# A change to a kernel

A Trainium2 kernel in raw Bass. Each change is traced through the code before it is run; then its result is given, and at the end why.

## The inputs

From the reference program:

~~~python
D_MODEL = 1024
BATCH = 1
SEQ = 512
DEPTH = 1
HEAD_DIM = 64
N_FOX_HEADS = 8
N_SB_HEADS = 8
FOX_WIDTH = N_FOX_HEADS * HEAD_DIM
SB_WIDTH = N_SB_HEADS * HEAD_DIM
MIX_WIDTH = FOX_WIDTH + SB_WIDTH
IN_COLS = 3 * FOX_WIDTH + 3 * SB_WIDTH + N_FOX_HEADS
Q_BLOCK = 128
N_MEM = 256
N_MEM_HEADS = 4
MEM_HEAD_DIM = D_MODEL // N_MEM_HEADS
D_FF = ((8 * D_MODEL // 3 + 255) // 256) * 256
CONV_WIDTH = 3
EPS = 1e-6
DEPTH_2 = 2
CHUNK = 64
N_A = DEPTH_2 // 2
N_B = DEPTH_2 - N_A
GMLP_BLOCK = 128
GATE_DIM = 2 * D_MODEL
A_GROUPS = 8
A_GROUP_DIM = GATE_DIM // A_GROUPS
B_HEADS = 8
QK_NOPE = 128
QK_ROPE = 64
V_HEAD = 128
Q_LORA = 384
KV_LORA = 256
ROPE_THETA = 10000.0
D_FF_2 = 4 * D_MODEL
_drawn_inputs = setup_inputs
def setup_inputs(seed=0):
    out = dict(first_inputs(seed))
    for name, value in second_inputs(seed + 1).items():
        if name != "x":
            out[name + "_2"] = value
    return out
def setup_inputs(seed=0):
    import zlib
    import numpy as np
    out = dict(_drawn_inputs(seed))
    spreads = {}
    factors = {'fox_out_g': 4.748,
     'sb_out_g': 4.637,
     'xattn_norm_g': 8.0,
     'mem_norm_g': 8.0,
     'ffn_norm_g': 4.35,
     'conv_b': 4.477,
     'a_ln_v_g_2': 4.817,
     'a_ln_v_b_2': 8.0,
     'b_q_norm_g_2': 8.0,
     'kv_src_norm_g_2': 4.44,
     'kv_a_norm_g_2': 3.653}
    for name, (base, spread) in spreads.items():
        noise = np.random.default_rng([zlib.crc32(name.encode()), seed]).standard_normal(out[name].shape)
        drawn = base * np.exp(spread * noise) if base else spread * noise
        out[name] = __import__('jax').numpy.asarray(drawn.astype(out[name].dtype))
    for name, factor in factors.items():
        out[name] = (out[name] * factor).astype(out[name].dtype)
    return out
~~~

## The kernel

This version passes the check below. Parts that the changes do not touch are left out, as marked.

~~~python
from contextlib import ExitStack
import numpy as np
import concourse.bass as bass
from concourse import mybir
F32 = mybir.dt.float32
F32R = mybir.dt.float32r
I32 = mybir.dt.int32
ALU = mybir.AluOpType
ACT = mybir.ActivationFunctionType
AX = mybir.AxisListType
P = 128
S = 512
D = 1024
KT = D // P
TT = S // P
# ... lines 16 to 24 left out
NOPE, ROPE, VH = 128, 64, 128
# ... lines 26 to 33 left out
VECTORS = [
# ... lines 35 to 37 left out
    [("a_ln_v_g_2", 16), ("a_ln_v_b_2", 16), ("b_q_norm_g_2", 3), ("kv_src_norm_g_2", 8),
     ("kv_a_norm_g_2", 2), ("final_norm_g_2", 8)],
# ... lines 40 to 119 left out
def build(nc, w, out):
# ... lines 121 to 123 left out
    with ExitStack() as ctx:
        def sb(name, shape, dt=F32):
            return ctx.enter_context(nc.sbuf_tensor(name, shape, dt))
        def sem(name):
            return ctx.enter_context(nc.semaphore(name))
# ... lines 129 to 138 left out
        ones = sb("ones", [P, P])
# ... lines 140 to 152 left out
        x_stage, mem_stage = at(0, TT, D), at(14336, MT, D)
# ... lines 154 to 156 left out
        x_squares, mem_squares = at(4096, TT, D), at(10240, MT, D)
        sq, sq_normed = at(0, KT, S), at(4096, KT, S)
        fox_q, fox_k, fox_v = at(0, 8, S), at(4096, 8, S), at(8192, TT, S)
        sb_k, mixed = at(4096, 4, S), at(10240, TT, S)
        squared, row_stats = at(19456, S), at(19968, 80)
        mem_k, mem_v, sb_v = at(12288, KT, NMEM), at(6144, MT, D), at(14336, TT, S)
# ... lines 163 to 170 left out
        gm_v, gm_u = at(0, TT, GATE), at(8192, 16, S)
# ... lines 172 to 174 left out
        mla_q, mla_k, mla_v, mla_qr = at(0, 8, S), at(4096, 8, S), at(8192, TT, 1024), at(12288, 8, S)
# ... lines 176 to 178 left out
        y_final, out_stage = at(4096, KT, S), at(8192, TT, D)
        OUT_PIECES = [(half, t) for half in range(2) for t in range(TT)]
# ... lines 181 to 187 left out
        bank = [ctx.enter_context(nc.psum_tensor(f"bank{i}", [P, S], F32)) for i in range(8)]
        tile_bank, s_bank, pt_bank, o_bank = bank[0:4], bank[4:6], bank[6], bank[7]
        col_bank, stat_bank, f_bank = pt_bank, o_bank, s_bank[1]
# ... lines 191 to 204 left out
        consts = sem("consts")
        masks_ready = sem("masks_ready")
        mla_ones = sem("mla_ones")
        mla_masked = sem("mla_masked")
        w_loaded = [sem("w_loaded0"), sem("w_loaded1")]
        w_hi_done = sem("w_hi_done")
        w_split = sem("w_split")
        w_split_pool = sem("w_split_pool")
        tile_full = sem("tile_full")
        tile_taken = sem("tile_taken")
        vec_t = sem("vec_t")
        hi_done = sem("hi_done")
        h_ready = sem("h_ready")
        g_ready = sem("g_ready")
        sq_done = sem("sq_done")
        acc_ready = sem("acc_ready")
        stat_full = sem("stat_full")
        std_done = sem("std_done")
        diag_ready = sem("diag_ready")
        spread_full = sem("spread_full")
        rows_ready = sem("rows_ready")
        own = sem("own")
        act_own = sem("act_own")
        act_out = sem("act_out")
        t_made = sem("t_made")
        s_full = sem("s_full")
        s_max = sem("s_max")
        s_taken = sem("s_taken")
        p_ready = sem("p_ready")
        pt_full = sem("pt_full")
        pt_taken = sem("pt_taken")
        pv_done = sem("pv_done")
        o_taken = sem("o_taken")
        c_ready = sem("c_ready")
        c_loaded = sem("c_loaded")
# ... lines 240 to 245 stand in the diff
        out_scalar = sem("out_scalar")
        stored = sem("stored")
        def cols_view(t, slot):
            return t[:, slot, :].rearrange("p (k n) -> p k n", n=COLS)
        def rows_view(t, slot):
            return t[:, slot, :].rearrange("p (k n) -> p k n", k=2)
        def quarter_view(t, slot):
            return t[:, slot, :].rearrange("p (k n) -> p k n", k=4)
        def gain(name, i=0):
            c = COLUMN[name] + i
            return vec[:, c:c + 1]
        def out_banks(tiles):
            four = [tile_bank[(tiles + q) % 4] for q in range(4)]
            return four + [s_bank[0], s_bank[1], o_bank, four[0]]
        UNITS = [(h, i) for h in range(8) for i in range(TT)]
        BLOCKS = [(h, i) for i in range(TT) for h in range(HEADS)]
        KEYS_AT = [s for s in range(16) for _ in range(2)]
        SB_VALUES_AT = range(16, 32)
        MEM_VALUES_AT = [s for s in range(8) for _ in range(2)] + list(range(8, 24))
        TURN_AT = (4, 8)
        MIX_AT = range(26, 34)
        MEM_UNITS = [(h, i) for h in range(MEM_HEADS) for i in range(TT)]
        FOX_PIECES, SB_PIECES = (5, 6, 9, 10, 13, 14, 18, 20, 27, 28, 33, 34), (1, 2, 5, 6, 10, 12, 18, 20, 27, 29)
        MEM_PIECES, MLA_PIECES = (2, 3, 13, 14, 17, 18), (5, 6, 21, 22, 29, 30)
        GATED_HI = [g_hi[:, 0:4, :], h_hi[:, 0:4, :], h_hi[:, 4:8, :], g_hi[:, 0:4, :]]
        GATED_LO = [g_lo[:, 0:4, :], h_lo[:, 0:4, :], h_lo[:, 4:8, :], g_lo[:, 0:4, :]]
        GROUP = {"fox": HEADS, "sb": HEADS, "mem": 2, "mla": TT}
        def keys(kind, i):
            return NMEM if kind == "mem" else P * (i + 1)
        CHUNKS, ENDS, LOADS = [], [], []
        passed, loads = 0, [0, 0]
        stream, NOT_SHARED = weight_stream(w)
        for item in stream:
            passed += item[1]
            if item[0] != "tiles":
# ... lines 281 to 289 left out
        def split_piece(c, j):
            size, _, _, used = CHUNKS[c]
            at = slice(j * size // PIECES, (j + 1) * size // PIECES)
# ... lines 293 to 298 left out
        def _(sp):
# ... lines 300 to 314 left out
            for k in range(4):
# ... lines 316 to 318 left out
                cut = slice(512 * half, 512 * half + 512)
                sp.dma_start(out.rearrange("(t p) n -> p t n", p=P)[:, t:t + 2, cut], out_stage[:, t:t + 2, cut])\
# ... lines 321 to 323 left out
        def _(pool):
            def in_turn(n, ins):
                ins.then_inc(consts, 1)
# ... lines 327 to 329 left out
            in_turn(2, G.memset(ones[:], 1.0))
# ... lines 331 to 374 left out
        def _(pe):
            chunk, tile, h_n, g_n, stats = Count(), Count(), Count(), Count(), Count()
# ... lines 377 to 381 left out
            def next_bank():
                if tile.n >= 4:
                    pe.wait_ge(tile_taken, tile.n - 3)
                return tile_bank[tile.n % 4]
            def full(last):
                last.then_inc(tile_full, 1)
# ... lines 388 to 398 left out
            def h_tiles(n=KT, first=0, cut=slice(0, S)):
                return [(h_hi[:, first + k, cut], h_lo[:, first + k, cut]) for k in range(n)]
            def mem_tiles(cut=slice(0, NMEM)):
                views = [t[:].rearrange("p a b -> p (a b)").rearrange("p (k n) -> p k n", n=NMEM) for t in (g_hi, g_lo)]
                return [(views[0][:, k, cut], views[1][:, k, cut]) for k in range(KT)]
            def w_tiles(n, cut, view=cols_view):
                slot = chunk.n % 2
                return [(view(w_hi, slot)[:, k, cut], view(w_lo, slot)[:, k, cut]) for k in range(n)]
            def by_feature(tiles=2, moving=None, arrive=None, n_tokens=S, first=0, pair=False):
                wait_chunk()
                for j in range(first, tiles):
                    dst = next_bank()[:, 0:n_tokens]
                    full(split_sum(dst, w_tiles(KT, slice(P * j, P * j + P)), moving or h_tiles(),
# ... lines 412 to 414 left out
            def token_part(first, half, t, ks, arrive=None):
                if t == 0 and ks[0] == 0:
                    wait_chunk()
                if half == 0 and ks[0] == 0:
                    pe.wait_ge(tile_taken, first + t - 3)
                for k in ks:
                    if arrive is not None and t == 0:
                        pe.wait_ge(h_ready, arrive + 4 * half + k + 1)
                    (a_hi, a_lo), = h_tiles(1, 4 * half + k, slice(P * t, P * t + P))
                    b_hi, b_lo = w_tiles(4, slice(0, 512), quarter_view)[k]
                    dst = tile_bank[(first + t) % 4][:]
# ... lines 426 to 430 left out
                if t == TT - 1 and ks[-1] == 3:
                    chunk.n += 1
            def by_token(arrive=None, between=lambda: None, at_part=(0, TT - 1)):
                first = tile.n
                for half in range(2):
                    for t in range(TT):
# ... lines 437 to 439 left out
            def back(granule, tiles=range(KT), in_h=False):
# ... lines 441 to 451 left out
                for n in tiles:
                    dst = next_bank()
                    full(split_sum(dst[:], w_tiles(2, slice(P * n, P * n + P), rows_view), moving))
                if tiles[-1] == KT - 1:
                    chunk.n += 1
            def down():
# ... lines 458 to 460 left out
                for k in range(4):
                    pe.wait_ge(g_ready, g_n.n + k + 1)
                    for n in range(4):
                        if k == 0:
                            pe.wait_ge(tile_taken, first + n - 3)
                        last = split_sum(tile_bank[(first + n) % 4][:], w_tiles(4, slice(P * n, P * n + P), quarter_view),
# ... lines 467 to 472 left out
                for n in range(4):
                    dst = next_bank()
                    full(split_sum(dst[:], w_tiles(4, slice(P * n, P * n + P), quarter_view), moving))
                chunk.n += 1
            def stat(acc, tokens=S, by_col=False, bank=stat_bank):
                pe.wait_ge(acc_ready, stats.n + 1)
                if group.n:
                    pe.wait_ge(o_taken, group.n)
                if stats.n:
                    pe.wait_ge(std_done, stats.n)
                if bank is not None:
                    last = nc.tensor.matmul(bank[:, 0:tokens], ones[:], acc, start=True, stop=True)
                for t in range(tokens // P if by_col else 0):
                    last = nc.tensor.matmul(col_bank[:, t:t + 1], acc[:, P * t:P * t + P], ones[:, 0:1],
                                            start=True, stop=True)
                last.then_inc(stat_full, 1)
                stats.n += 1
            def attention(kind, units, scores, values, n_after=lambda s: None, v_tiles=0, late=lambda s: 0):
# ... lines 491 to 494 left out
                for s in range(n + 3):
                    if s < n:
                        u = first + s
                        if s == 0 or late(s - 1) != late(s):
                            pe.wait_ge(tile_taken, v_end - v_tiles - late(s))
# ... lines 500 to 503 left out
                    if 0 <= s - 3 < n:
# ... lines 505 to 507 left out
                        if s == 3 and v_tiles:
                            pe.wait_ge(tile_taken, v_end)
# ... lines 510 to 529 left out
            def several(ops):
                for j, (dst, a, b, first, last) in enumerate(ops):
                    ins = nc.tensor.matmul(dst, a, b, start=first, stop=last)
                return ins
            def keep_busy(n):
                for _ in range(n):
                    nc.tensor.matmul(tile_bank[3][:, 0:P], ones[:], ones[:], start=True, stop=True)
# ... lines 537 to 544 left out
            def spread(n, dst, src):
                pe.wait_ge(diag_ready, n)
                nc.tensor.matmul(dst, ones[:], src, start=True, stop=True).then_inc(spread_full, 1)
            def turn_x(n):
# ... lines 549 to 554 left out
                for t in range(TT):
# ... lines 556 to 564 left out
            def mem_keys(piece):
# ... lines 566 to 568 left out
                dst = next_bank()[:, 0:NMEM] if quarter == 0 else tile_bank[tile.n % 4][:, 0:NMEM]
                last = split_sum(dst, w_tiles(KT, slice(P * j, P * j + P)), mem_tiles(),
# ... lines 571 to 575 left out
            def mem_values_of(piece):
# ... lines 577 to 579 left out
                b = next_bank() if piece % 8 == 0 else tile_bank[tile.n % 4]
                last = split_sum(b[:, COLS * t:COLS * t + COLS], mem_tiles(slice(P * t, P * t + P)),
                                 w_tiles(KT, slice(0, COLS)), part=range(2 * quarter, 2 * quarter + 2))
# ... lines 583 to 585 left out
            def turn_mixed(n):
                b = next_bank()
                for t in range(TT):
# ... lines 589 to 601 left out
            def first_part(n, k):
# ... lines 603 to 606 left out
                cut = slice(P * n, P * n + P)
                stationary = [tuple(quarter_view(v, q // 4)[:, q % 4, cut] for v in (w_hi, w_lo)) for q in range(KT)]
                return split_sum(tile_bank[n][:], stationary, h_tiles(), part=range(k, k + 1))
# ... lines 610 to 624 left out
            spread(2, col_bank[:, 0:NMEM], diag_mem)
# ... lines 626 to 628 left out
            split_sum(f_bank[:], w_tiles(KT, slice(0, P)), h_tiles()).then_inc(f_full, 1)
# ... lines 630 to 641 left out
            def first_queries(ks):
                if ks[0] == 0:
                    wait_chunk()
                dst = next_bank() if ks[0] == 0 else tile_bank[tile.n % 4]
                last = split_sum(dst[:], w_tiles(KT, slice(0, P)), h_tiles(), part=ks)
# ... lines 647 to 674 left out
            def of_fox(half, piece):
                n, ks = piece // 2, range(2 * (piece % 2), 2 * (piece % 2) + 2)
                if piece == 0:
                    wait_chunk()
                    pe.wait_ge(tile_taken, fox_end)
                dst = next_bank() if piece % 2 == 0 else tile_bank[tile.n % 4]
                last = split_sum(dst[:], w_tiles(4, slice(P * n, P * n + P), quarter_view), h_tiles(4), part=ks)
# ... lines 682 to 696 left out
            for k in range(4):
                pe.wait_ge(tile_taken, sb_end - 3 + k)
                for n in range(4):
                    if k == 0:
                        pe.wait_ge(tile_taken, first + n - 3)
                    last = split_sum(tile_bank[(first + n) % 4][:], w_tiles(4, slice(P * n, P * n + P), quarter_view),
# ... lines 703 to 707 left out
            for n in range(4):
                dst = next_bank()
                full(split_sum(dst[:], w_tiles(4, slice(P * n, P * n + P), quarter_view), moving))
# ... lines 711 to 713 left out
            stat(sq[:, 0, :])
# ... lines 715 to 729 left out
            stat(sq[:, 0, :])
# ... lines 731 to 736 left out
            def two_stats():
                pe.wait_ge(acc_ready, stats.n + 2)
                pe.wait_ge(std_done, stats.n)
                for j, acc in enumerate((sq[:, 0, :], sq_normed[:, 0, :])):
                    for t in range(TT):
                        last = nc.tensor.matmul(col_bank[:, TT * j + t:TT * j + t + 1], acc[:, P * t:P * t + P],
                                                ones[:, 0:1], start=True, stop=True)
                last.then_inc(stat_full, 2)
                stats.n += 2
# ... lines 746 to 759 left out
            for half in range(2):
# ... lines 761 to 763 left out
                full(nc.tensor.matmul(b[:], ones[:], ws_t[:, 4 * half:4 * half + 4, :], start=True, stop=True))
# ... lines 765 to 768 left out
            def spatial(n):
                for c in range(4):
                    b = next_bank()
                    for t in range(TT):
# ... lines 773 to 775 left out
            def out_half(n, half):
                wait_chunk()
                for c in range(4):
                    dst = next_bank()
                    for k in range(4):
                        if half == 0 and c == 0:
                            pe.wait_ge(g_ready, g_n.n + k + 1)
                        last = split_sum(dst[:], w_tiles(4, slice(P * c, P * c + P), quarter_view),
# ... lines 784 to 797 left out
            def mlp():
                by_feature(arrive=h_n.n)
                h_n.n += KT
                stat(sq[:, 0, :])
# ... lines 802 to 810 left out
            stat(sq[:, 0, :])
# ... lines 812 to 814 left out
            stat(lat_sq[:, 0, :])
# ... lines 816 to 824 left out
            for p in range(4):
                wait_chunk()
                slot = chunk.n % 2
                views = [t[:, slot, 0:1152].rearrange("p (k n) -> p k n", n=384) for t in (w_hi, w_lo)]
                for j in (2, 0, 1):
                    dst = next_bank()
                    full(split_sum(dst[:], [(views[0][:, k, P * j:P * j + P], views[1][:, k, P * j:P * j + P])
                                            for k in range(3)], h_tiles(3)))
                chunk.n += 1
                halves_swapped(1 + p)
                if p == 1:
                    stat(lat_sq[:, 3, :], by_col=True, bank=None)
            spread(5, stat_bank[:], diag_kv)
            pe.wait_ge(h_ready, h_n.n + 2)
            h_n.n += 2
            for c in range(2):
                wait_chunk()
                for h in range(4):
                    dst = next_bank()
                    full(split_sum(dst[:], w_tiles(2, slice(256 * h, 256 * h + P), rows_view), h_tiles(2, 3)))
                slot = chunk.n % 2
                vals = [tuple(rows_view(t, slot)[:, k, :].rearrange("p (h n) -> p h n", n=256)[:, :, P:256]
                              for t in (w_hi, w_lo)) for k in range(2)]
                for t in range(TT):
                    dst = next_bank()
                    full(split_sum(dst[:].rearrange("p (h n) -> p h n", n=P),
                                   h_tiles(2, 3, slice(P * t, P * t + P)), vals))
                chunk.n += 1
            def mla_scores(h, i, dst):
                n = P * (i + 1)
                return several([(dst, mla_q[:, h, P * i:P * i + P], mla_k[:, h, 0:n], True, False),
                                (dst, mla_qr[:, h, P * i:P * i + P], rope_k[h % 2][:, 0:n], False, True)])
            def mla_values(h, i, pt):
                return several([(o_bank[:, P * i:P * i + P], mla_v[:, k, P * h:P * h + P],
                                 pt[:, P * k:P * k + P], k == 0, k == i) for k in range(i + 1)])
            attention("mla", UNITS, mla_scores, mla_values,
                      lambda s: back((s - 12) // 8, [(s - 12) % 8]) if s >= 12 else None, v_tiles=4)
# ... lines 862 to 874 stand in the diff
                    last = nc.tensor.transpose(out_banks(tile.n)[q][:, P * n:P * n + P],
                                               y_final[:, 4 * half + n, P * t:P * t + P], ident[:])
                last.then_inc(out_full, 1)
        @block.vector
        def _(dve):
            V = nc.vector
            tile, hi_n, g_n, mine, stats, acts, made = (Count() for _ in range(7))
            sq_n, unit, group = Count(), Count(), Count()
            def keep_order(ins):
                ins.then_inc(own, 1)
                mine.n += 1
            def settle():
                dve.wait_ge(own, mine.n)
            low_n = Count()
            def split_low(pieces=PIECES):
                for _ in range(pieces):
                    if low_n.n < PIECES * len(CHUNKS):
                        c, j = low_n.n // PIECES, low_n.n % PIECES
                        low_n.n += 1
                        if j == 0 or not SHARED[c]:
                            hi, lo, src = split_piece(c, j)
                            dve.wait_ge(w_hi_done, PIECES * c + j + 1)
                            V.tensor_tensor(lo, src, hi.bitcast(F32), ALU.subtract).then_inc(w_split, 1)
            def take(fn):
                dve.wait_ge(tile_full, tile.n + 1)
                b = tile_bank[tile.n % 4]
                fn(b).then_inc(tile_taken, 1)
                tile.n += 1
            def low_half(lo, hi, src, scale, ready):
                dve.wait_ge(hi_done, hi_n.n + 1)
                hi_n.n += 1
                if scale is None:
                    V.tensor_tensor(lo, src, hi.bitcast(F32), ALU.subtract).then_inc(ready, 1)
                else:
                    V.scalar_tensor_tensor(lo, src, scale, hi.bitcast(F32), ALU.mult, ALU.subtract).then_inc(ready, 1)
            def lo_h(n, name):
                g = mix0_gain[:, n:n + 1] if name == "final, mix0" else gain(name, n)
# ... lines 912 to 919 left out
            def sum_squares(s, n_tiles):
# ... lines 921 to 923 left out
                while n > 1:
                    m = n // 2
                    ins = V.tensor_tensor(s[:, 0:m, :], s[:, 0:m, :], s[:, n - m:n, :], ALU.add)
                    n -= m
                    if n > 1:
                        keep_order(ins)
                        settle()
                ins.then_inc(acc_ready, 1)
            def finish_rstd(row, col=None):
                stats.n += 1
                dve.wait_ge(std_done, stats.n)
# ... lines 935 to 938 left out
            def put_on_diagonal(dst, col, n=TT):
# ... lines 940 to 943 left out
            def back_tile(n):
                take(lambda b: V.tensor_tensor(x[:, n, :], b[:], x[:, n, :], ALU.add))
# ... lines 946 to 970 left out
            def attention(kind, units, out_group, between):
                n, per = len(units), GROUP[kind]
                first = unit.n
                for s in range(n + 4):
                    if 0 <= s - 2 < n:
# ... lines 976 to 982 left out
                        elif kind == "sb":
# ... lines 984 to 1027 left out
            for j, (col, dst, n) in enumerate(((rstd_col[:, 0:4], diag_x, TT), (rstd_col[:, 4:6], diag_mem, MT))):
# ... lines 1029 to 1042 left out
            def head_queries(rows, then):
                for n in range(4):
                    def two_heads(b):
                        for j in range(2):
                            r = slice(HD * j, HD * j + HD)
# ... lines 1048 to 1052 left out
            def fox_keys(then):
                for n in range(4):
                    def two_heads(b):
                        for j in range(2):
                            r = slice(HD * j, HD * j + HD)
# ... lines 1058 to 1069 left out
            head_queries(lambda r: slice(0, HD), lambda n: split_low() if n == 1 else None)
# ... lines 1071 to 1074 left out
            V.tensor_scalar(f_z[0:8, :], f_z[0:8, :], b_forget[0:8], None, ALU.add).then_inc(t_made, 1)
            made.n += 1
            m_hi, m_lo = (t[:].rearrange("p a b -> p (a b)").rearrange("p (k n) -> p k n", n=NMEM) for t in (g_hi, g_lo))
            def lows_of_mem(pair):
                for n in (2 * pair, 2 * pair + 1):
                    low_half(m_lo[:, n, :], m_hi[:, n, :], mem_t[:, n, :], gain("mem_norm_g", n), h_ready)
            def beside_keys(n):
# ... lines 1082 to 1087 left out
                if n == 0:
# ... lines 1089 to 1094 left out
                    V.tensor_tensor_scan(f_z[0:8, :], one_col[0:8].to_broadcast([8, S]), f_a[0:8, :], 0.0,
                                         ALU.mult, ALU.add).then_inc(c_ready, 1)
            fox_keys(beside_keys)
            lows_of_mem(3)
            for t in range(TT):
# ... lines 1100 to 1115 left out
            def normed():
# ... lines 1117 to 1120 left out
                for t in range(TT):
                    ins = V.tensor_scalar(mixed[:, t, :], mixed[:, t, :], mix_rs[:, t:t + 1], None, ALU.mult)
                ins.then_inc(t_made, 1)
                made.n += 1
            def take_mixed(hi, lo, name, n):
                dve.wait_ge(hi_done, hi_n.n + 1)
                hi_n.n += 1
                take(lambda b: V.scalar_tensor_tensor(lo[:, n, :], b[:], gain(name, n), hi[:, n, :].bitcast(F32),
                                                      ALU.mult, ALU.subtract))
            def beside_fox(s):
# ... lines 1131 to 1133 left out
                for t in range(TT):
# ... lines 1135 to 1165 left out
            sum_squares(sq, KT)
# ... lines 1167 to 1193 left out
            sum_squares(sq, KT)
# ... lines 1195 to 1201 left out
            def gated(pair):
                def w_col(name, j):
                    return gain(name, 2 * pair + (j % 2) + 22 * (j // 2))
                for j in range(4):
                    acts.n += 1
                    dve.wait_ge(act_out, acts.n)
                    keep_order(V.scalar_tensor_tensor(conv_y[:, j, :], conv_u[:, j, 1:S + 1], w_col("conv_w1", j),
                                                      conv_y[:, j, :], ALU.mult, ALU.add))
                for j in range(4):
                    dve.wait_ge(own, mine.n - 3 + j)
                    V.scalar_tensor_tensor(conv_y[:, j, :], conv_u[:, j, 0:S], w_col("conv_w0", j),
                                           conv_y[:, j, :], ALU.mult, ALU.add).then_inc(t_made, 1)
# ... lines 1214 to 1243 left out
            sum_squares(sq, KT)
# ... lines 1245 to 1247 left out
            keep_order(V.tensor_tensor(both, of_x, col_bank[:, TT:2 * TT], ALU.mult))
# ... lines 1249 to 1256 left out
            def gate_values(n):
                for t in range(TT):
# ... lines 1259 to 1266 left out
            dve.wait_ge(tile_taken, tile.n)
# ... lines 1268 to 1273 left out
            for t in range(TT):
# ... lines 1275 to 1289 left out
            for t in range(TT):
                ins = V.tensor_scalar(gm_v[:, t, :], gm_v[:, t, :], ln_mv[:, t, 0:1], ln_std[:, t:t + 1],
                                      ALU.subtract, ALU.mult)
                if t < TT - 1:
# ... lines 1294 to 1296 left out
            ins.then_inc(gm_ready, 1)
            for n in range(5, 14):
# ... lines 1299 to 1301 left out
                if n < 5 + KT:
                    V.scalar_tensor_tensor(x[:, n - 5, :], x[:, n - 5, :], gain("final_norm_g", n - 5),
                                           rstd[:, 0, :], ALU.mult, ALU.mult)
            def spatial_biases(n):
                for j in range(4):
                    keep_order(V.scalar_tensor_tensor(bias_of[j][:, 0, :], ws_sum[:, 2 * n + j // 2, :],
                                                      gain("a_ln_v_b_2", 4 * n + j), bs_all[:, 2 * n + j // 2, :],
                                                      ALU.mult, ALU.add))
                settle()
            def take_spatial(n):
                lows_done()
                for j in range(4):
                    take(lambda b: V.scalar_tensor_tensor(
                        t_four[:, j, :].rearrange("p (t n) -> p t n", n=P), b[:].rearrange("p (t n) -> p t n", n=P),
                        gain("a_ln_v_g_2", 4 * n + j), bias_of[j].to_broadcast([P, TT, P]), ALU.mult, ALU.add))
            def times_u(n, j):
                dve.wait_ge(tile_taken, spatial_end + j - 3)
# ... lines 1319 to 1362 left out
            def rope_angles(step):
                if step == 0:
                    for j in range(2):
                        rows = slice(64 - 64 * j, 128 - 64 * j)
                        V.memset(rope_k[j][rows, :], MASKED).then_inc(mla_ones, 1)
                        V.memset(rope_k[1 - j][rows, :], 1.0).then_inc(mla_ones, 1)
                if step >= 3:
                    j = step - 3
                    rows = slice(64 - 64 * j, 128 - 64 * j)
# ... lines 1372 to 1383 left out
                elif step == 1:
                    keep_order(V.tensor_scalar(turns, ang, 1.0 / (2 * np.pi), 12582912.0, ALU.mult, ALU.add))
# ... lines 1386 to 1388 left out
                elif step == 2:
                    c1 = 6.28125
                    c2 = 0.0019350051879882812
                    c3 = 2 * np.pi - c1 - c2
                    for c in (c1, c2, c3):
                        keep_order(V.scalar_tensor_tensor(ang, turns, -c, ang, ALU.mult, ALU.add))
                        settle()
                else:
                    y = turned[:, step - 3, :]
                    keep_order(V.tensor_scalar(y, ang, float(np.pi / 2) if step == 3 else phase, None, ALU.add))
                    settle()
                    keep_order(V.tensor_scalar(turns, y, float(np.pi), -2 * np.pi, ALU.is_gt, ALU.mult))
                    settle()
                    keep_order(V.tensor_tensor(y, y, turns, ALU.add))
                    settle()
                    V.tensor_scalar(y, y, 3.1415925, -3.1415925, ALU.min, ALU.max).then_inc(t_made, 1)
                    made.n += 1
            def mlp(following):
                sum_squares(sq, KT)
                split_low()
                finish_rstd(rstd[:, 0, :])
                def up(granule):
                    for j in range(2):
                        take(lambda b: V.scalar_tensor_tensor(r_buf[:, j, :], b[:], 0.0, rstd[:, 0, :],
                                                              ALU.max, ALU.mult))
                    for j in range(2):
                        lo_g(granule, j, t_buf[:, j, :])
                    split_low()
                up(0)
                up(1)
                for n in range(7):
                    down()
                    up(0)
                    if following and n < 5:
                        rope_angles(n)
                    up(1)
# ... lines 1425 to 1440 stand in the diff
            mlp("mix1")
            sum_squares(sq, KT)
            split_low()
            for n in range(4):
                low_half(g_lo[:, n, :], g_hi[:, n, :], x[:, n, :], gain("kv_src_norm_g_2", n), h_ready)
            finish_rstd(rstd[:, 0, :])
            for n in range(3):
                take(scaled(lat_q[:, n, :], rstd[:, 0, :]))
                if n == 1:
                    split_low()
            for n in range(4, KT):
                lo_h(n, "kv_src_norm_g_2")
            split_low()
            for n in range(3):
                low_half(h_lo[:, n, :], h_hi[:, n, :], lat_q[:, n, :], gain("b_q_norm_g_2", n), h_ready)
            sum_squares(lat_sq[:, 0:3, :], 3)
            for n in range(2):
                take(scaled(lat_kv[:, n, :], rstd[:, 0, :]))
            split_low()
            acts.n += 2
            dve.wait_ge(act_out, acts.n)
            def rotated(n, tables, others=lambda: None):
                settle()
                dve.wait_ge(rope_copied, n + 1)
                take(lambda b: V.tensor_tensor(rope_a, b[:], tables[0], ALU.mult))
                others()
                take(lambda b: V.tensor_tensor(rope_b, b[:], tables[1], ALU.mult))
                dve.wait_ge(tile_taken, tile.n)
            scale = (NOPE + ROPE) ** -0.5
            finish_rstd(rstd[:, 1, :])
            for j, table in enumerate((rope_cos, rope_sin)):
                keep_order(V.scalar_tensor_tensor(rope_q[:, j, :], table, scale, rstd[:, 1, :], ALU.mult, ALU.mult))
            rotated(0, (rope_cos, rope_sin))
            keep_order(V.tensor_tensor(rope_a, rope_a, rope_b, ALU.add))
            settle()
            for j in range(2):
                r = slice(ROPE * j, ROPE * j + ROPE)
                keep_order(V.tensor_tensor(rope_k[j][r, :], rope_a[r, :], rstd[r, 0, :], ALU.mult))
            split_low()
            for p in range(4):
                rotated(1 + p, (rope_q[:, 0, :], rope_q[:, 1, :]), lambda: [take(scaled(mla_q[:, 2 * p + j, :], rstd[:, 1, :], scale)) for j in range(2)])
                for j in range(2):
                    r = slice(ROPE * j, ROPE * j + ROPE)
                    keep_order(V.tensor_tensor(mla_qr[r, 2 * p + j, :], rope_a[r, :], rope_b[r, :], ALU.add))
                if p == 0:
                    sum_squares(lat_sq[:, 3:5, :], 2)
                    for n in range(2):
                        low_half(h_lo[:, 3 + n, :], h_hi[:, 3 + n, :], lat_kv[:, n, :], gain("kv_a_norm_g_2", n),
# ... lines 1489 to 1494 left out
            for c in range(2):
                for h in range(4):
                    take(scaled(mla_k[:, 4 * c + h, :], rstd_kv))
                for t in range(TT):
# ... lines 1499 to 1518 left out
            stats.n += 1
            dve.wait_ge(std_done, stats.n)
# ... lines 1521 to 1529 left out
        def _(act):
            A = nc.scalar.activation
            tile, hi_n, made, stats, acts, unit = (Count() for _ in range(6))
# ... lines 1533 to 1541 left out
            def split_high(pieces=PIECES):
                for _ in range(pieces):
                    if high_n.n < PIECES * len(CHUNKS):
# ... lines 1545 to 1548 left out
                        elif j == 0:
                            act.wait_ge(w_loaded[c % 2], LOADS[c])
                            if c >= 2:
                                act.wait_ge(tile_full, ENDS[c - 2])
                        A(hi, src, ACT.Copy).then_inc(w_hi_done, 1)
                        high_n.n += 1
            def beside(steps):
                return lambda s: split_high(1) if s + 1 in steps else None
            def taken(n=1):
                tile.n += n
                act.wait_ge(tile_taken, tile.n)
            def squares(s, n, src):
                A(s[:, n, :], src, ACT.Square).then_inc(sq_done, 1)
            def high_half(dst, src, scale=1.0):
                A(dst, src, ACT.Copy, scale=scale).then_inc(hi_done, 1)
                hi_n.n += 1
            def prep(n, name, s=None):
                if name == "final, mix0":
                    high_half(h_hi[:, n, :], x[:, n, :], mix0_gain[:, n:n + 1])
                elif name:
                    high_half(h_hi[:, n, :], x[:, n, :], gain(name, n))
                squares(sq if s is None else s, n, x[:, n, :])
                if not name:
                    A(y_final[:, n, :], x[:, n, :], ACT.Copy, scale=gain("final_norm_g_2", n)).then_inc(y_ready, 1)
            def root(row, col, row_src, col_src, width):
                stats.n += 1
                act.wait_ge(stat_full, stats.n)
                if row is not None:
                    ins = A(row, row_src, ACT.Sqrt, scale=1.0 / width, bias=eps_t)
                if col is not None:
                    ins = A(col, col_src, ACT.Sqrt, scale=1.0 / width, bias=eps_t)
                ins.then_inc(std_done, 1)
            def back(last=False, name=None):
                if not last:
                    tile.n += KT
                    split_high()
                    return
                for n in range(KT):
                    taken()
                    if n == 6:
                        act.wait_ge(tile_full, tile.n + 1)
                    prep(n, name)
# ... lines 1591 to 1597 stand in the diff
                        tile.n += 1
                    if n == 3:
                        split_high()
                act.wait_ge(tile_full, tile.n)
                then()
                split_high()
            def hi_g(granule, from_t=True):
                for j in range(2):
                    if from_t:
                        made.n += 1
                        act.wait_ge(t_made, made.n)
                    high_half(g_hi[:, 2 * (granule % 2) + j, :], t_buf[:, j, :])
            def attention(kind, units, n_after=lambda s: None, n_group=lambda g: None):
                n, per = len(units), GROUP[kind]
                first = unit.n
                for s in range(n + 4):
                    if 0 <= s - 2 < n:
                        u = first + s - 2
                        h, i = units[s - 2]
                        nk = keys(kind, i)
                        act.wait_ge(pt_full, u + 1)
                        if u >= 2:
                            act.wait_ge(pv_done, u - 1)
                        A(prob_t[:, u % 2, 0:nk], pt_bank[:, 0:nk], ACT.Copy).then_inc(pt_taken, 1)
                    if s < n:
                        u = first + s
                        h, i = units[s]
                        nk = keys(kind, i)
                        if kind == "sb":
                            act.wait_ge(s_full, u + 1)
                        else:
                            act.wait_ge(s_max, u + 1 - (0 if kind == "fox" else len(BLOCKS)))
                        if u >= 2:
                            act.wait_ge(pt_full, u - 1)
                        src, dst = s_bank[u % 2][:, 0:nk], prob[:, u % 2, 0:nk]
                        if kind == "sb":
                            A(dst, src, ACT.Sigmoid)
                            A(keep[:, u % 2, 0:nk], src, ACT.Sigmoid, scale=-1.0).then_inc(s_taken, 1)
                        else:
                            total = row_sums[:, u:u + 1] if kind == "fox" else row_sum[:, u % 2:u % 2 + 1]
                            A(dst, src, ACT.Exp, bias=neg_max[:, u % 2:u % 2 + 1], accum_out=total).then_inc(s_taken, 1)
# ... lines 1639 to 1643 left out
            def take_row(n, row, b):
                act.wait_ge(spread_full, n)
                A(row, b, ACT.Copy).then_inc(rows_ready, 1)
            def token_squares(unused, stage, k, col, done):
                A(unused[:, k, :], stage[:, k, :], ACT.Square, accum_out=rstd_col[:, col + k:col + k + 1]).then_inc(done, 1)
            def token_root(col, done, n):
                act.wait_ge(done, n)
                A(col, col, ACT.Sqrt, scale=1.0 / D, bias=eps_t).then_inc(first_std, 1)
            A(rstd_col[:, 11:12], eps_t, ACT.Copy)
            split_high(1)
            act.wait_ge(own, 1)
            for n in range(KT):
                act.wait_ge(x_copied, n + 1)
                high_half(h_hi[:, n, :], x[:, n, :], gain("attn_norm_g", n))
# ... lines 1658 to 1664 left out
            token_root(rstd_col[:, 0:4], x_squared, TT)
# ... lines 1666 to 1671 left out
            take_row(2, rstd[:, 1, 0:NMEM], col_bank[:, 0:NMEM])
# ... lines 1673 to 1676 left out
            A(f_a[0:8, :], f_z[0:8, :], ACT.Abs).then_inc(act_own, 1)
            act.wait_ge(act_own, 1)
            A(f_a[0:8, :], f_a[0:8, :], ACT.Exp, scale=-1.0).then_inc(act_own, 1)
            act.wait_ge(act_own, 2)
            A(f_a[0:8, :], f_a[0:8, :], ACT.Ln, bias=one_col[0:8]).then_inc(act_out, 1)
            acts.n += 1
            for n in range(4):
# ... lines 1684 to 1686 left out
                for k in (2 * n, 2 * n + 1):
                    taken()
                    high_half(m_hi[:, k, :], mem_t[:, k, :], gain("mem_norm_g", k))
            tile.n += 4
            split_high()
            def squares_of_group(first_group, steps):
                def fn(s):
                    if s >= 11 and (s - 4) % HEADS == HEADS - 1:
                        g = (s - 4) // HEADS
                        act.wait_ge(o_taken, first_group + g + 1)
                        A(squared, mixed[:, g, :], ACT.Square, accum_out=mix_ss[:, g:g + 1]).then_inc(act_own, 1)
# ... lines 1698 to 1700 left out
            def mixed_root(n):
                act.wait_ge(act_own, n)
                A(mix_rs, mix_ss, ACT.Sqrt, scale=1.0 / 512, bias=eps_t).then_inc(act_out, 1)
                acts.n += 1
            def high_of_mixed(hi, name, n):
                act.wait_ge(tile_full, tile.n + 1)
                A(hi[:, n, :], tile_bank[tile.n % 4][:], ACT.Copy, scale=gain(name, n)).then_inc(hi_done, 1)
# ... lines 1708 to 1712 left out
            tile.n += KT + TT
# ... lines 1714 to 1738 left out
            def mem_split(g):
                if g % 2:
                    act.wait_ge(o_taken, start_group + g + 1)
                    if g // 2 >= 2:
                        act.wait_ge(tile_full, start_tile + 8 * (g // 2 - 1))
# ... lines 1744 to 1749 left out
            def up(granule):
                for j in range(4):
                    if j % 2:
                        split_high()
                    taken()
                    c = 2 * granule + (j % 2) + 22 * (j // 2)
                    A(conv_y[:, j, :], conv_u[:, j, 2:], ACT.Identity, scale=gain("conv_w2", c),
                      bias=gain("conv_b", c)).then_inc(act_out, 1)
                    acts.n += 1
                made.n += 4
                for j in range(2):
                    act.wait_ge(t_made, made.n - 3 + j)
                    A(conv_s[:, j, :], conv_y[:, j, :], ACT.Silu).then_inc(act_out, 1)
# ... lines 1763 to 1779 left out
            for n in range(KT):
                A(sq_normed[:, n, :], x[:, n, :], ACT.Square, scale=gain("final_norm_g", n)).then_inc(sq_done, 1)
            root(None, rstd_col[:, 0:4], None, col_bank[:, 0:4], D)
# ... lines 1783 to 1785 left out
            def gelu_values(n):
                for t in range(TT):
                    if t in (0, 3):
                        split_high()
                    taken()
                    v = gm_v[:, t, 512 * n:512 * n + 512]
                    A(v, v, ACT.Gelu).then_inc(act_out, 1)
                    acts.n += 1
            def gelu_u(n):
                A(gm_u[:, n, :], gm_u[:, n, :], ACT.Gelu).then_inc(act_out, 1)
# ... lines 1796 to 1804 left out
            taken(2)
            made.n += 1
            act.wait_ge(t_made, made.n)
            A(ln_std, ln_std, ACT.Sqrt, bias=eps_t).then_inc(act_out, 1)
            acts.n += 1
            split_high()
            for n in range(14):
                if n >= 3 and n % 2:
                    split_high()
                if n >= 2:
                    taken()
# ... lines 1816 to 1823 left out
            for n in (14, 15):
                if n == 15:
                    split_high()
                taken()
# ... lines 1828 to 1835 left out
            def mlp(following):
                root(rstd[:, 0, :], None, stat_bank[:], None, D)
                def up(granule):
                    for j in range(2):
                        taken()
                        A(t_buf[:, j, :], r_buf[:, j, :], ACT.Square)
                        A(g_hi[:, 2 * (granule % 2) + j, :], r_buf[:, j, :], ACT.Square).then_inc(hi_done, 1)
# ... lines 1843 to 1846 left out
                for n in range(7):
# ... lines 1848 to 1850 left out
                    if following and n == 5:
                        for j, table in enumerate((rope_cos, rope_sin)):
                            made.n += 1
                            act.wait_ge(t_made, made.n)
                            A(table, turned[:, j, :], ACT.Sin).then_inc(act_out, 1)
# ... lines 1856 to 1859 left out
            for n in range(4):
                high_half(g_hi[:, n, :], x[:, n, :], gain("kv_src_norm_g_2", n))
            root(rstd[:, 0, :], None, stat_bank[:], None, D)
            split_high()
            taken(3)
            for n in range(4, KT):
                high_half(h_hi[:, n, :], x[:, n, :], gain("kv_src_norm_g_2", n))
            split_high()
            for n in range(3):
                high_half(h_hi[:, n, :], lat_q[:, n, :], gain("b_q_norm_g_2", n))
            for n in range(3):
                squares(lat_sq, n, lat_q[:, n, :])
            for n in range(2):
                taken()
                squares(lat_sq, 3 + n, lat_kv[:, n, :])
            split_high()
            def copy_rope(n):
                act.wait_ge(tile_full, tile.n + 1)
                A(rope_raw[:, n % 2, :], tile_bank[tile.n % 4][:], ACT.Copy).then_inc(rope_copied, 1)
# ... lines 1879 to 1882 left out
            for n in range(2):
                high_half(h_hi[:, 3 + n, :], lat_kv[:, n, :], gain("kv_a_norm_g_2", n))
            for p in range(4):
                copy_rope(1 + p)
                tile.n += 4
                if p == 2:
                    root(None, rstd_col[:, 8:12], None, col_bank[:, 0:4], KV_LORA)
# ... lines 1890 to 1894 left out
            def mla_split(g):
                if g % 2:
                    act.wait_ge(o_taken, start_group_2 + g + 1)
                    if g // 2 >= 2:
                        act.wait_ge(tile_full, start_tile_2 + 8 * (g // 2 - 1))
# ... lines 1900 to 1905 left out
            root(None, rstd_col[:, 0:4], None, col_bank[:, 0:4], D)
            made.n += 1
            act.wait_ge(t_made, made.n)
            for q in range(1, len(OUT_PIECES), 2):
                half, t = OUT_PIECES[q]
                act.wait_ge(out_full, q + 1)
                A(out_stage[:, t, 512 * half:512 * half + 512], out_banks(tile.n)[q][:], ACT.Copy,
                  scale=rstd_col[:, t:t + 1]).then_inc(out_scalar, 1)
# ... lines 1914 to 1947 left out
~~~

## The check

Each version is built for the chip and then run in the instruction-level simulator with its race detector on. The run must end, and the outputs must be finite and agree with the reference within bounds. A version can fail by a data race, a semaphore race, a deadlock, NaN or inf, wrong values, a read of memory that it has not written, or a refusal by the build. The simulator fills memory that was never written with NaN and refuses most reads of bytes that still belong to an earlier tile.

## Change 1, to the kernel above

~~~diff
--- before.py
+++ after.py
@@ -240,6 +240,7 @@
         q_filled = sem("q_filled")
         gm_ready = sem("gm_ready")
         y_ready = sem("y_ready")
+        last_sq = sem("last_sq")
         rope_copied = sem("rope_copied")
         out_full = sem("out_full")
         out_vector = sem("out_vector")
@@ -862,13 +863,25 @@
             back(2, [7])
             back(3)
             mlp()
+            def last_stat():
+                pe.wait_ge(acc_ready, stats.n + 1)
+                pe.wait_ge(std_done, stats.n)
+                for t in range(TT):
+                    nc.tensor.matmul(col_bank[:, t:t + 1], sq[:, 0, P * t:P * t + P], ones[:, 0:1], start=(t == 0), stop=False)
+                for t in range(TT):
+                    if t % 2 == 0:
+                        pe.wait_ge(last_sq, t // 2 + 1)
+                    last = nc.tensor.matmul(col_bank[:, t:t + 1], sq[:, KT - 1, P * t:P * t + P], ones[:, 0:1],
+                                            start=False, stop=(t == TT - 1))
+                last.then_inc(stat_full, 1)
+                stats.n += 1
             for q, (half, t) in enumerate(OUT_PIECES):
                 if t == 0:
                     pe.wait_ge(y_ready, 4 * half + 4)
                 if q < 4:
-                    pe.wait_ge(tile_taken, tile.n - 3 + q)
+                    pe.wait_ge(tile_taken, tile.n - 3 + q + (q == 3))
                 elif q == 4:
-                    stat(sq[:, 0, :], by_col=True, bank=None)
+                    last_stat()
                 elif q == 7:
                     pe.wait_ge(out_vector, 1)
                 for n in range(4):
@@ -1425,16 +1438,21 @@
                 if following:
                     down(following)
                     return
-                for n in range(KT):
+                for n in range(KT - 1):
                     back_tile(n)
                     if n >= 2:
                         add_squares(n - 1)
-                add_squares(KT - 1)
+                add_squares(KT - 2)
+                dve.wait_ge(tile_full, tile.n + 1)
+                for cut in (slice(0, 256), slice(256, 512)):
+                    ins = V.tensor_tensor(x[:, KT - 1, cut], tile_bank[tile.n % 4][:, cut], x[:, KT - 1, cut], ALU.add)
+                    ins.then_inc(tile_taken, 1)
+                tile.n += 1
             def add_squares(n):
                 dve.wait_ge(sq_done, sq_n.n + n + 1)
                 settle()
                 ins = V.tensor_tensor(sq[:, 0, :], sq[:, 0, :], sq[:, n, :], ALU.add)
-                if n < KT - 1:
+                if n < KT - 2:
                     keep_order(ins)
                 else:
                     ins.then_inc(acc_ready, 1)
@@ -1591,7 +1609,16 @@
                 split_high()
             def down(last=False, name=None, then=lambda: None):
                 for n in range(KT):
-                    if last:
+                    if last and not name and n == KT - 1:
+                        for j in range(2):
+                            cut = slice(256 * j, 256 * j + 256)
+                            if j == 0:
+                                taken()
+                            else:
+                                act.wait_ge(tile_taken, tile.n + 1)
+                            A(sq[:, n, cut], x[:, n, cut], ACT.Square).then_inc(last_sq, 1)
+                        A(y_final[:, n, :], x[:, n, :], ACT.Copy, scale=gain("final_norm_g_2", n)).then_inc(y_ready, 1)
+                    elif last:
                         taken()
                         prep(n, name)
                     else:
~~~

### Trace

1. Hunks in order.
   - New semaphore `last_sq`.
   - PE: `last_stat` replaces `stat(sq[:, 0, :], by_col=True, bank=None)` at q == 4. It touches `col_bank` (bank 6) columns 0..3, `sq` tiles 0 and 7, `acc_ready`, `std_done`, `last_sq` and `stat_full`. The q == 3 wait on `tile_taken` rises by one.
   - Vector: the last down loop stops at tile 6. `add_squares(KT - 2)` becomes the final add, and tile 7 of `x` is added in two 256-column halves, each raising `tile_taken`. The test that chooses `acc_ready` moves to n = 6.
   - Scalar: tile 7 of the unnamed last down squares two halves, each raising `last_sq`, then writes `y_final`.

2. Vector order. Let T be the tile count after the last down, so the down's tiles are T-8..T-1. The loop takes n = 0, 1, 2, then `add_squares(1)`; after n = 3 comes `add_squares(2)`; after n = 6 comes `add_squares(5)`. The explicit call then does `add_squares(6)`. Tiles 1..6 are each added once into `sq[:, 0, :]`, which began as tile 0's square. For n < 6 the increment is `own` through `keep_order`, and the next call's `settle()` waits for it. For n = 6 it is `acc_ready`, exactly once, as before.

3. Does `add_squares(6)` ask for a square that never comes? It waits for `sq_n.n + 7`. Scalar's `prep` supplies `sq_done` for n = 0..6, seven increments. Tile 7 no longer raises `sq_done`, and the printed final code no longer asks for an eighth. Scalar's tile 6 needs only the sixth-index take, which Vector issued before this call. No cycle.

4. Last tile on Vector. It waits for `tile_full` at `tile.n + 1` = T and reads `tile_bank[(T-1) % 4]`. Half one raises `tile_taken` to T, half two to T+1. `tile.n += 1` brings the Python count to T, so `out_banks(tile.n)` on Vector still agrees with PE. The halves write disjoint columns of `x[:, 7, :]`, so neither reads what the other writes. Operands are fp32, with one PSUM input and one SBUF input, which is legal.

5. Scalar. For n = 7, `taken()` makes `tile.n` = T and waits for T, which is half one complete. It squares columns 0:256. The second trip waits for `tile.n + 1` = T+1 and squares 256:512. Could T be met by something other than half one? Vector's takes are the printed increments; VectorE is a strict FIFO, and both halves carry their own completion increments, so T means half one. Half two may be writing columns 256:512 while Scalar reads 0:256: disjoint bytes. The `y_final[:, 7, :]` copy follows the T+1 wait and so sees all of `x[:, 7, :]`. It raises `y_ready` to 8, as `prep` did. `prep` with no name did only squares and this copy, so nothing is lost.

6. Does the branch catch another down? It needs `last and not name`. The first mlp passes "mix1" on Vector; Scalar's call line is left out, but `prep` raises `y_ready` in the unnamed case only, which marks the final one.

7. PE's bank reuse. `out_banks(T)[q]` for q < 4 is `tile_bank[(T+q) % 4]`, last holding tile T-4+q. q = 0 needs T-3, q = 1 needs T-2, q = 2 needs T-1. q = 3 reuses tile T-1's bank, and with two increments there it must wait for T+1; `- 3 + q + (q == 3)` gives T+1. With T alone PE would have written the bank while Vector read its second half, but the added term prevents that. Inside `down`, PE's highest wait concerns tiles four earlier, so the doubled increment does not disturb it.

8. Waits dropped with `stat`. The `if group.n: pe.wait_ge(o_taken, group.n)` is gone. The final `mlp()` on PE ran `stat(sq[:, 0, :])` after the last attention, with the same `group.n`, so that wait already passed on this queue. `acc_ready` at `stats.n + 1` and `std_done` at `stats.n` remain. Bank 6 was last read by Scalar as `pt_bank` in the mla attention; the mlp root's `std_done` comes later in Scalar's FIFO, so waiting for it orders those reads before the new writes. Bank 7's root read is ordered likewise.

9. PSUM bits. In the first loop, t = 0 has start=True into column 0; t = 1, 2, 3 have start=False. Do columns 1..3 add onto old data? The Trainium skill's PSUM page says a `first_mm` matmul clears the bits of the entire 2 KiB bank on the quadrants written, and M = 128 covers all four quadrants. Columns 1..3 thus have clear bits and are overwritten, setting them. The second loop has start=False everywhere, so each column adds tile 7's sum to its own. No second start comes in between. Only t = 3 carries stop; the same page says `last_mm` has no observable effect, and the bank is treated as one group closed by its last matmul.

10. Operands of the second loop. Columns t = 0 and 1 read `sq[:, 7, 0:256]` after `last_sq` >= 1; t = 2 and 3 read 256:512 after `last_sq` >= 2. Scalar is FIFO, so value 1 is the first half. `sq[:, 0, :]` is final after `acc_ready`. `sq` tile 7 lies at 3584..4096 of the region and `y_final` starts at 4096, so they do not overlap. Scalar's tile 7 write follows `tile_taken` = T, long after Vector's previous tree sum read that tile.

11. Deadlock. At q = 4 PE first waits for `y_ready` 8, then enters `last_stat`. Scalar produces both `last_sq` values and `y_ready` 8 without PE's later work; its `root` waits for `stat_full`, which `last_stat` then raises once. Matmuls complete in program order, so the increment on the last covers all eight. Scalar's `root(None, rstd_col[:, 0:4], None, col_bank[:, 0:4], D)` reads exactly those columns.

12. Values: the eight squares are still summed, the last one in PSUM in fp32, a harmless change of association. Vector's final lines, 1519 to 1529, are partly left out; their visible wait is on `std_done`, unaffected by the extra `tile_taken`.

13. Weighing. No fault was found. The riskiest access is q == 3 writing the bank whose second half Vector still reads, closed by `(q == 3)`; next is the start=False write of columns 1..3, closed by the bank-wide clear at t == 0. What remains is a possible builder or simulator objection to the single start over four columns, which nothing supports. The forecast is a pass.

Verdict before the run: it passes the check (chance of passing: 91 in 100).

### Result

The version passed the check.

## Why change 1 passed

A near version deadlocked:

~~~text
DeadlockException: Deadlock detected!
simulate(): machine quiescent with 14 timeline(s) still parked — deadlock:
  Core 0: ACT is stuck at I-16653 (EventSemaphore, just before kernel.py:1597): tile_full (Sem126) is 547 and must be >= 548. Everything found on this core that adds to it has run; PE I-11143 (Matmult, kernel.py:398) is the last in program order.
  Core 0: PL is stuck at I-16678 (EventSemaphore, just after kernel.py:374): barrier_Pool_Activation_PE_DVE_SP_gather (Sem96) is 0 and must be >= 4. ACT I-16669 (Drain, just after kernel.py:1936) would add 1, but comes 8 instructions after I-16653, where ACT is stuck; 3 more instructions would add to it.
[cut]
~~~

From that version to this one:

~~~diff
--- before.py
+++ after.py
@@ -1613,5 +1613,8 @@
                         for j in range(2):
                             cut = slice(256 * j, 256 * j + 256)
-                            taken()
+                            if j == 0:
+                                taken()
+                            else:
+                                act.wait_ge(tile_taken, tile.n + 1)
                             A(sq[:, n, cut], x[:, n, cut], ACT.Square).then_inc(last_sq, 1)
                         A(y_final[:, n, :], x[:, n, :], ACT.Copy, scale=gain("final_norm_g_2", n)).then_inc(y_ready, 1)
~~~

The easiest thing to break was Scalar's count of tiles. Vector now raises `tile_taken` twice for the last tile, while PE raises `tile_full` once, so the two semaphores no longer share one count. `taken()` adds one to `tile.n` and waits on `tile_taken`. Called for both halves, it leaves `tile.n` at T + 1. Both waits are still met, since the halves bring `tile_taken` to T and T + 1. After the loop, however, `act.wait_ge(tile_full, tile.n)` asks for a full tile that PE never makes.

The near version shows this. ACT is stuck with `tile_full` at 547, needing 548, and everything that adds to it has run, so T is 547. In the passing version `if j == 0: taken()` advances the count once. The second half uses `act.wait_ge(tile_taken, tile.n + 1)`, which waits for the same 548 on `tile_taken` and leaves `tile.n` at 547. The wait on `tile_full` then passes. The rule comes from the code and the message: where waits on two semaphores are built from one Python count, each wait must ask for a value that its own semaphore reaches.

On PE, `(q == 3)` makes the reuse of the split tile's bank wait for the second half. One start at t == 0 clears the whole bank's bits by the PSUM page, so the later starts can be False.

The trace in hindsight. The forecast was right. Step 5 decided most of it: `tile.n` becomes T once and the second wait uses T + 1. The trace never carried that count on to `act.wait_ge(tile_full, tile.n)` after the loop, where the near version hung; step 11 dismissed deadlock through `last_sq`, `y_ready` and `stat_full` alone. Step 7 closed the bank reuse and step 9 the single start over four columns. Step 6 rested partly on a left-out call line, and step 12 on left-out Vector lines. The pass settles step 13's doubt whether the builder or simulator objects to that single start; it settles nothing about the chip, which was not run.

To carry over. When one tile's release is split into several semaphore increments, follow each engine's Python tile count past the loop into every later wait, and check it separately against the semaphore that gained increments and the one that did not.
